# A change to a kernel

A Trainium2 kernel in raw Bass. Each change is traced through the code before it is run; then its result is given, and at the end why.

## The inputs

From the reference program:

~~~python
D_MODEL = 2048
BATCH = 1
SEQ = 512
DEPTH = 1
GMLP_CHUNK = 128
GMLP_GROUPS = 4
GMLP_GROUP_DIM = 128
GMLP_WIDTH = GMLP_GROUPS * GMLP_GROUP_DIM
DN_HEADS = 8
DN_HEAD_DIM = 128
DN_WIDTH = DN_HEADS * DN_HEAD_DIM
DN_CONV = 4
DN_CHUNK = 64
XA_HEADS = 4
XA_HEAD_DIM = 128
XA_WIDTH = XA_HEADS * XA_HEAD_DIM
N_MEM = 256
MIX_WIDTH = GMLP_WIDTH + DN_WIDTH + XA_WIDTH
EPS = 1e-6
SEG_WIDTHS = (GMLP_WIDTH, GMLP_WIDTH, GMLP_WIDTH,
              DN_WIDTH, DN_WIDTH, DN_WIDTH, DN_WIDTH, DN_HEADS, DN_HEADS,
              XA_WIDTH, XA_WIDTH)
IN_WIDTH = sum(SEG_WIDTHS)
SPLIT_POINTS = tuple(sum(SEG_WIDTHS[:i + 1]) for i in range(len(SEG_WIDTHS) - 1))
CHUNK = 64
Q_BLOCK = 128
HEAD_DIM = 128
D_MIX = D_MODEL
D_SB = D_MIX // 2
D_CH = D_MIX - D_SB
N_HEADS_SB = D_SB // HEAD_DIM
N_HEADS_CH = D_CH // HEAD_DIM
LEFT_CHUNKS = 8
BAND = LEFT_CHUNKS + 1
REL_CLIP = 256
N_REL = REL_CLIP + CHUNK
D_IN = 4 * D_SB + 4 * D_CH
NORM_EPS = 1e-6
NEG_BIG = -1e30
def setup_inputs(seed=0):
    out = dict(first_inputs(seed))
    for name, value in second_inputs(seed + 1).items():
        if name != "x":
            out[name + "_2"] = value
    return out
def setup_inputs(seed=0):
    import zlib
    import numpy as np
    out = dict(_drawn_inputs(seed))
    spreads = {}
    factors = {'gmlp_ln_g': 4.169,
     'gmlp_ln_b': 3.996,
     'gmlp_bs': 3.055,
     'mem_norm_g': 8.0,
     'norm_g_2': 6.546,
     'q_norm_g_2': 8.0,
     'k_norm_g_2': 8.0,
     'rel_bias_2': 8.0}
    for name, (base, spread) in spreads.items():
        noise = np.random.default_rng([zlib.crc32(name.encode()), seed]).standard_normal(out[name].shape)
        drawn = base * np.exp(spread * noise) if base else spread * noise
        out[name] = __import__('jax').numpy.asarray(drawn.astype(out[name].dtype))
    for name, factor in factors.items():
        out[name] = (out[name] * factor).astype(out[name].dtype)
    return out
~~~

## The kernel

This version passes the check below. Parts that the changes do not touch are left out, as marked.

~~~python
from contextlib import ExitStack
import numpy as np
import concourse.bass as bass
from concourse import mybir
P = 128
S = 512
D = 2048
KT = D // P
NB = S // P
EPS = 1e-6
SCALE = float(P) ** -0.5
NEG = -1e30
GM, DN, XA, MEM = 4, 8, 4, 256
# ... lines 14 to 19 left out
U_DN = U_X + 2 * XA
U_ZU = U_DN + 4 * DN
U_O1 = U_ZU + 2 * GM
U_D2 = U_O1 + KT
U_O2 = U_D2 + 8 * DN
U_END = U_O2 + KT
# ... lines 26 to 33 left out
C_LN, C_MEM, C_FIN, C_LN2 = 0, KT, 2 * KT, 3 * KT
# ... lines 35 to 39 left out
C_ALL = C_EVEN + LEVELS
# ... lines 41 to 47 left out
        self.eng, self.sem, self.base, self.n = eng, sem, 0, 0
# ... lines 49 to 58 left out
def build(nc, w, w_ab, xT, memT, rows_in, consts, negatives, params, ws_t, bs_b, ln_rows, rel, x1_dram, rows_dram, outT):
    with ExitStack() as ctx:
# ... lines 61 to 65 left out
        raw = [sb(f"raw{i}", [P, KT * P]) for i in range(2)]
        w_hi = [sb(f"w_hi{i}", [P, KT * P], F32R) for i in range(2)]
        w_lo = [sb(f"w_lo{i}", [P, KT * P], F32R) for i in range(2)]
# ... lines 69 to 78 left out
        par = sb("par", [P, C_ALL])
# ... lines 80 to 85 left out
        bank = [ctx.enter_context(nc.psum_tensor(f"gemm{i}", [P, S], F32)) for i in range(2)]
        pb = [ctx.enter_context(nc.psum_tensor(f"pb{i}", [P, S], F32)) for i in range(6)]
# ... lines 88 to 90 left out
        Y, E, SS, SQ = tl(0), tl(1), tl(2), tl(3)
# ... lines 92 to 108 left out
        LB, SPB, WB = (scratch[:, i * S:i * S + NB * (NB + 1) // 2 * P] for i in (9, 12, 15))
# ... lines 110 to 117 left out
        MEMRAW, XR = tl(4, 8), tl(15)
# ... lines 119 to 136 left out
        AB = 2 * DN
        def pair(a, two):
            return a.rearrange("p (r two t) -> p r two t", two=2, t=P)[:, :, two, :]
        def turned(a):
            return pair(a, 1)[:, :, ::-1]
# ... lines 142 to 148 left out
        def bits(base, k):
            return par[:, base + k:base + k + 1]
# ... lines 151 to 155 left out
        def v3(a):
            return a.rearrange("p (c t) -> p c t", t=P)
        UP = [0, 512, 896, 1152]
        UN = [S - P * b for b in range(NB)]
# ... lines 160 to 169 stand in the diff
            dn_y dn_sig dn_s dn_sq dn_sl dn_ss dn_r dn_n
            rows_t rows_out rows_in eg kb dec_in dec_e kk at ai tp kbg m_lvl y_ps yt u_ps u_sb w_ps xy
            ks_ps vd vn_ps vn o_ps s_ps st o_sq o_sl o_ss o_r qg
# ... lines 173 to 179 stand in the diff
        @block.sync
        def _(sp):
            def load(u, slot):
                sp.dma_start(raw[slot][:, :], w[u]).then_inc(sem[f"w_in{slot}"], 16)
            def piece(u, f, n=1):
                c = slice(f * S, (f + n) * S)
                return sp.dma_start(raw[u][:, c], w[u][:, c])
            def mem(k, n, done):
                m = slice(k * MEM, (k + n) * MEM)
                sp.dma_start(MEMRAW[:, m], memT[:, m]).then_inc(sem[done], 16)
            piece(0, 0).then_inc(sem["early_in0"], 16)
            mem(0, 2, "par_in")
            mem(2, 2, "mem_in1")
            for f in (1, 2, 3):
                piece(0, f).then_inc(sem[f"early_in{f}"], 16)
            piece(1, 0).then_inc(sem["next_in"], 16)
            mem(4, 4, "mem_in2")
            piece(1, 1, 3).then_inc(sem["w_in1"], 16)
            mem(8, 4, "mem_in3")
            for u in (2, 3):
                sp.wait_ge(sem["hi"], 4 * (u - 1))
                sp.wait_ge(sem["lo"], 4 * (u - 1))
                load(u, u % 2)
                if u == 2:
                    mem(12, 4, "mem_in4")
            with sp.Fori(1, U_END // 2 - 1) as i:
                for slot in range(2):
                    sp.wait_ge(sem["hi"], 8 * i + 4 * slot + 4)
                    sp.wait_ge(sem["lo"], 8 * i + 4 * slot + 4)
                    load(2 * i + 2 + slot, slot)
            sp.wait_ge(sem["evac"], U_O2 + KT)
            sp.dma_start(outT[KT - 1], blk(OUTS, NB, NB)).then_inc(sem["par_in"], 16)
            sp.wait_ge(sem["par_in"], 48)
        @block.gpsimd
        def _(pool):
            def rows(h):
                for j, row in enumerate((GROW, BROW)):
                    pool.dma_start(row.rearrange("p (c t) -> p c t", t=P), rows_dram[j].rearrange("(c h) t -> h c t", h=DN)[h].partition_broadcast(P))\
# ... lines 218 to 221 left out
            def x_rows(i):
                if i >= 2:
                    pool.wait_ge(sem["row_sq"], i - 1)
# ... lines 225 to 229 left out
            pool.dma_start(WAB, w_ab).then_inc(sem["wab_in"], 16)
# ... lines 231 to 249 left out
            for j in range(2):
                for q in range(NB):
                    t = slice(q * 32, (q + 1) * 32)
# ... lines 253 to 256 left out
            def head(h, last=False):
                pool.wait_ge(sem["at"], h + 1)
                for k in range(LEVELS):
                    if k >= 2:
                        pool.wait_ge(sem["xy"], LEVELS * h + k - 1)
                    nc.gpsimd.tensor_tensor(v3(blk(ML, NB * (k % 2), 2)), pair(AT, 0),
                                            C[f"level{k}"].rearrange("p (c t) -> p c t", c=1).broadcast_to([P, 2, P]),
# ... lines 264 to 270 left out
            with pool.Fori(0, DN - 1) as h:
# ... lines 272 to 277 left out
            with pool.Fori(0, KT // 2 - 1) as i:
# ... lines 279 to 285 left out
            pool.wait_ge(sem["o1_r12"], 1)
            pool.dma_start(BIAS, rel[0]).then_inc(sem["b_bias"], 16)
            with pool.Fori(1, DN) as h:
                pool.wait_ge(sem["b_add"], NB * h)
                pool.dma_start(BIAS, rel[h]).then_inc(sem["b_bias"], 16)
            pool.wait_ge(sem["mixed"], M1 + 2 * DN)
            for s in range(2):
# ... lines 293 to 298 stand in the diff
            pool.wait_ge(sem["evac"], U_O2 + KT - 1)
            pool.dma_start(outT[KT - 2], blk(OUTS, 0, NB)).then_inc(sem["o2_st0"], 16)
            for s in range(2):
                pool.wait_ge(sem[f"o2_st{s}"], 8 * KT - 16 * s)
        @block.scalar
        def _(act):
            st = Steps(act, sem["act_steps"])
            A = nc.scalar.activation
            def hi(u, slot, mid=None):
                act.wait_ge(sem[f"w_in{slot}"], 8 * u + 8 * slot)
                act.wait_ge(sem["unit"], u - 1)
                for q in range(4):
                    c = slice(q * S, (q + 1) * S)
                    A(w_hi[slot][:, c], raw[slot][:, c], ACT.Copy).then_inc(sem["hi"], 1)
                    if mid and q == 0:
                        mid()
            def sigmoid(ready, n, done):
                act.wait_ge(sem[ready], n)
                st.then(A(E, SS, ACT.Exp, scale=-1.0))
                st.then(A(E, E, ACT.Ln, bias=1.0))
                A(E, E, ACT.Exp, scale=-1.0).then_inc(sem[done], 1)
# ... lines 320 to 322 left out
            def rsqrt(dst, src, scale, ready, n, done):
                act.wait_ge(sem[ready], n)
                st.then(A(dst, src, ACT.Ln, bias=eps[:, 0:1], scale=scale))
                A(dst, dst, ACT.Exp, scale=-0.5).then_inc(sem[done], 1)
            def operand_hi(k, n=S):
                t = bass.ds(k * n, n) if not isinstance(k, int) else slice(k * n, (k + 1) * n)
                A(act_hi[:, t], big[:, t], ACT.Copy).then_inc(sem["act_hi"], 1)
            act.preload_act_table_set("natural_log_exp_and_others")
            act.dma_start(par[:, :], params).then_inc(sem["par_in"], 16)
            act.wait_ge(sem["init"], 1)
            def piece(u, f):
                c = slice(f * S, (f + 1) * S)
                A(w_hi[u][:, c], raw[u][:, c], ACT.Copy).then_inc(sem["hi"], 1)
            def mem_hi(k0, n, done, at=16):
                act.wait_ge(sem[done], at)
                for k in range(k0, k0 + n):
                    A(memory(k)[:, 0:MEM], MEMRAW[:, k * MEM:(k + 1) * MEM], ACT.Copy,
                      scale=par[:, C_MEM + k:C_MEM + k + 1]).then_inc(sem["act_hi"], 1)
# ... lines 341 to 343 left out
            mem_hi(2, 2, "mem_in1")
# ... lines 345 to 347 left out
            act.wait_ge(sem["next_in"], 16)
            piece(1, 0)
            mem_hi(4, 4, "mem_in2")
# ... lines 351 to 353 left out
            hi(2, 0, lambda: mem_hi(8, 4, "mem_in3"))
            def row_squares(i):
                t = ROW_ORDER[i]
                act.wait_ge(sem[f"slot_in{i % 2}"], 16 * (i // 2) + 16)
                A(ROWS[i % 2], ROWS[i % 2], ACT.Square, accum_out=RCOL[:, t:t + 1]).then_inc(sem["row_sq"], 1)
            def row_scales(t0, t1, n):
                act.wait_ge(sem["row_sq"], n)
                r = RCOL[:, t0:t1]
                st.then(A(r, r, ACT.Ln, bias=eps[:, 0:1], scale=1.0 / D))
                st.then(A(r, r, ACT.Exp, scale=-0.5))
                for t in range(t0, t1):
                    ins = A(blk(DIAG, t), C["ident"], ACT.Copy, scale=RCOL[:, t:t + 1])
                ins.then_inc(sem["diag"], 1)
            def x_hi(i0, i1):
                for i in range(i0, i1):
# ... lines 369 to 371 left out
                    A(act_hi[:, k * S:(k + 1) * S], big[:, k * S:(k + 1) * S], ACT.Copy,
                      scale=par[:, C_LN + k:C_LN + k + 1]).then_inc(sem["act_hi"], 1)
            hi(3, 1, lambda: mem_hi(12, 4, "mem_in4"))
            hi(4, 0)
            x_hi(0, 2)
            hi(5, 1)
            x_hi(2, 4)
            hi(6, 0)
            row_squares(0)
            hi(7, 1)
            x_hi(4, 6)
            hi(U_V, 0)
            row_squares(1)
            x_hi(6, 8)
            hi(U_V + 1, 1)
# ... lines 387 to 391 left out
            hi(U_V + 2, 0)
            x_hi(12, KT)
            act.wait_ge(sem["x_ps"], 1)
            A(XR, pb[1][:, :], ACT.Copy).then_inc(sem["x_r"], 1)
            act.wait_ge(sem["consts_in"], 64)
            A(sums[:, :], SUMS_IN, ACT.Copy)
            for i in range(XT, MT + XT):
# ... lines 399 to 405 stand in the diff
            A(gate["beta"][:, :], gate["beta"][:, :], ACT.Exp, scale=-1.0).then_inc(sem["ab_act"], 1)
            hi(U_X, U_X % 2)
            act.wait_ge(sem["ab_gc"], 1)
            A(gate["egl"][:, :], gate["a"][:, :], ACT.Exp)
            A(gate["ekd"][:, :], gate["t"][:, :], ACT.Exp).then_inc(sem["ab_e"], 1)
            def gelu(u, n):
# ... lines 412 to 414 left out
                st.then(A(E, SQ, ACT.Exp, scale=-GELU_SLOPE))
                st.then(A(E, E, ACT.Ln, bias=1.0))
                A(E, E, ACT.Exp, scale=-1.0).then_inc(sem["ge_sig"], 1)
            def v_in(c):
# ... lines 419 to 422 left out
                A(blk(GV, NB * c, NB), chunk_bank[c][:, :], ACT.Copy, scale=RCOL[:, MT + c:MT + c + 1]).then_inc(sem["evac"], 1)
# ... lines 424 to 426 left out
            def v_sig(c):
                e = blk(VTOK, NB * c, NB)
                act.wait_ge(sem["ge_t"], c + 1)
                st.then(A(e, e, ACT.Exp, scale=-GELU_SLOPE))
                st.then(A(e, e, ACT.Ln, bias=1.0))
                A(e, e, ACT.Exp, scale=-1.0).then_inc(sem["ge_sig"], 1)
            def v_var(c):
# ... lines 434 to 436 left out
                st.then(A(r, r, ACT.Ln, bias=eps[:, 0:1], scale=1.0 / (GM * P)))
                A(r, r, ACT.Exp, scale=-0.5).then_inc(sem["ln_r"], 1)
# ... lines 439 to 445 left out
            hi(U_X + 1, (U_X + 1) % 2)
# ... lines 447 to 449 left out
            with act.Fori(0, XA) as i:
                st.enter(i, 2)
                hi(2 * i + U_X + 2, U_X % 2)
                for b in range(2):
                    act.wait_ge(sem["x_max"], 2 * i + b + 1)
                    for c in (2 * b, 2 * b + 1):
                        m = slice((c % 2) * MEM, (c % 2 + 1) * MEM)
# ... lines 457 to 460 left out
                A(v3(MVH), head_values(i), ACT.Copy).then_inc(sem["x_pt"], 1)
                for b in range(2):
                    act.wait_ge(sem["x_tp"], 2 * i + b + 1)
                    A(XPH[:, b * S:(b + 1) * S], pb[2 + b][:, :], ACT.Copy).then_inc(sem["x_pt"], 1)
                hi(2 * i + U_X + 3, (U_X + 1) % 2)
# ... lines 466 to 474 left out
            def level(h, k):
                if k == LEVELS - 1:
                    act.wait_ge(sem["y_ps"], h + 1)
                    A(YI, pb[4][:, :], ACT.Copy)
                act.wait_ge(sem["u_ps"], (LEVELS - 1) * h + k)
                if k < LEVELS - 1:
                    A(UI[:, 0:P], pb[2][:, 0:P], ACT.Copy).then_inc(sem["u_sb"], 1)
                else:
                    A(UI[:, 0:P], pb[2][:, 0:P], ACT.Copy, scale=bits(C_ODD, k))
                    A(UI[:, P:2 * P], pb[2][:, 0:P], ACT.Copy, scale=bits(C_EVEN, k)).then_inc(sem["u_sb"], 1)
            def new_value(h, c):
                act.wait_ge(sem["vn_ps"], NB * h + c + 1)
                A(VN, pb[1][:, 0:P], ACT.Copy).then_inc(sem["vn"], 1)
# ... lines 488 to 491 left out
            def dn_hi(h, j):
                hi(4 * h + (U_DN + j + 2), (U_DN + j) % 2)
            def q_or_k(h, j, p=None):
# ... lines 495 to 501 left out
                squares(NSH, SQ, SS, "dn_sq")
# ... lines 503 to 521 left out
            def z_unit(g):
                hi(2 * g + (U_ZU + 2), U_ZU % 2)
# ... lines 524 to 573 left out
            st.then(A(E, SQ, ACT.Exp, scale=-GELU_SLOPE))
            st.then(A(E, E, ACT.Ln, bias=1.0))
            A(E, E, ACT.Exp, scale=-1.0).then_inc(sem["ge_sig"], 1)
            hi(U_O1 + 1, (U_O1 + 1) % 2)
            act.wait_ge(sem["gated"], GM)
            operand_hi(KT - 1)
            def o1_squares(k):
                def at(n):
                    return bass.ds(n, 1) if not isinstance(n, int) else slice(n, n + 1)
# ... lines 583 to 586 left out
                A(SS, x1, ACT.Square, scale=par[:, at(k + C_FIN)]).then_inc(sem["o1_sq"], 1)
            with act.Fori(0, KT // 2 - 1) as i:
                for j in range(2):
                    o1_squares(2 * i + j)
                    hi(2 * i + (U_O1 + j + 2), (U_O1 + j) % 2)
            o1_squares(KT - 2)
            hi(U_D2, U_D2 % 2)
            def x1_hi(k):
                t = slice(k * S, (k + 1) * S)
                A(act_hi[:, t], big[:, t], ACT.Copy, scale=g2[:, k:k + 1]).then_inc(sem["act_hi"], 1)
# ... lines 597 to 606 left out
            hi(U_D2 + 1, (U_D2 + 1) % 2)
            rsqrt(R1, pb[0][:, :], 1.0 / D, "o1_ss", 1, "o1_r1")
            rsqrt(R12, R12, 1.0 / D, "o1_t", 1, "o1_r2")
            def d2_head(h, last=False):
                u = 8 * h + U_D2
                def next_hi(j):
                    hi(u + j + 2, (U_D2 + j) % 2)
                for j in range(3):
                    next_hi(j)
                    if j < 2:
                        act.wait_ge(sem["evac"], u + (j + 1))
                        A([QH, KH][j], [QA, KA][j], ACT.Copy).then_inc(sem["a_hi"], 1)
                for i, c in enumerate(reversed(range(NB))):
# ... lines 620 to 622 left out
                    st.then(A(lb, lb, ACT.Exp, scale=-1.0))
# ... lines 624 to 630 left out
                for b in range(NB):
                    act.wait_ge(sem["a_tp"], NB * h + b + 1)
                    A(WBH[:, UP[b]:UP[b] + UN[b]], pb[b][:, 0:UN[b]], ACT.Copy).then_inc(sem["a_wh"], 1)
                for j in range(2):
# ... lines 635 to 640 left out
                    A([QH, KH][j], [QB, KBN][j], ACT.Copy).then_inc(sem["b_hi"], 1)
# ... lines 642 to 647 left out
                A(VTH, pb[4][:, :], ACT.Copy).then_inc(sem["b_vh"], 1)
# ... lines 649 to 652 left out
                for b in range(NB):
                    act.wait_ge(sem["b_tp"], NB * h + b + 1)
                    A(PTH[:, UP[b]:UP[b] + UN[b]], pb[b][:, 0:UN[b]], ACT.Copy).then_inc(sem["b_pt"], 1)
# ... lines 656 to 662 left out
                if last:
                    act.wait_ge(sem["unit"], U_O2)
# ... lines 665 to 667 left out
            with act.Fori(0, DN - 1) as h:
# ... lines 669 to 671 left out
            d2_head(DN - 1, True)
            act.wait_ge(sem["mixed"], M1 + 2 * DN)
            operand_hi(KT - 1)
            with act.Fori(0, KT // 2 - 1) as i:
# ... lines 676 to 681 stand in the diff
            V = nc.vector
            def lo(u, slot, quarters=range(4)):
                for q in quarters:
                    dve.wait_ge(sem["hi"], 4 * u + (q + 1))
                    c = slice(q * S, (q + 1) * S)
                    V.tensor_tensor(w_lo[slot][:, c], raw[slot][:, c], w_hi[slot][:, c].bitcast(F32), ALU.subtract)\
                        .then_inc(sem["lo"], 1)
            def unit(u):
                dve.wait_ge(sem["unit"], u + 1)
            def operand_lo(k, before):
                t = bass.ds(k * S, S) if not isinstance(k, int) else slice(k * S, (k + 1) * S)
                dve.wait_ge(sem["act_hi"], k + (before + 1))
                V.tensor_tensor(act_lo[:, t], big[:, t], act_hi[:, t].bitcast(F32), ALU.subtract).then_inc(sem["act_lo"], 1)
            def chunks(mask):
                return mask.rearrange("p (c t) -> p c t", c=1).broadcast_to([P, NB, P])
            V.memset(eps[:, :], EPS).then_inc(sem["init"], 1)
            V.memset(WARM, 0.0).then_inc(sem["init"], 1)
            for u in range(4):
                lo(u, u % 2, (0,))
                for k in range(4 * u, 4 * u + 4):
                    dve.wait_ge(sem["act_hi"], k + 1)
                    V.scalar_tensor_tensor(memory(k)[:, MEM:S], MEMRAW[:, k * MEM:(k + 1) * MEM],
                                           par[:, C_MEM + k:C_MEM + k + 1], memory(k)[:, 0:MEM].bitcast(F32),
                                           ALU.mult, ALU.subtract).then_inc(sem["act_lo"], 1)
                lo(u, u % 2, (1, 2, 3))
            V.tensor_tensor(g2[:, :], par[:, C_FIN:C_FIN + KT], par[:, C_LN2:C_LN2 + KT], ALU.mult)
            def x_low(i):
                k = X_ORDER[i]
                t = slice(k * S, (k + 1) * S)
                dve.wait_ge(sem["act_hi"], KT + i + 1)
                V.scalar_tensor_tensor(act_lo[:, t], big[:, t], par[:, C_LN + k:C_LN + k + 1], act_hi[:, t].bitcast(F32),
                                       ALU.mult, ALU.subtract).then_inc(sem["act_lo"], 1)
            def mem_out(quad):
                for f in range(4):
                    if f < 3:
                        dve.wait_ge(sem["m_ps"], 3 * quad + f + 1)
# ... lines 718 to 720 left out
                    dst = (MVF if f % 2 else MK)[:, n * MEM:(n + 1) * MEM]
                    V.tensor_reduce(dst, mem_bank[4 * quad + f][:, :].rearrange("p (h m) -> p m h", m=MEM), AX, ALU.add)\
                        .then_inc(sem["evac"], 1)
            lo(4, 0)
# ... lines 725 to 731 stand in the diff
            lo(6, 0)
            x_low(2)
            x_low(3)
            lo(7, 1)
            x_low(4)
            x_low(5)
            lo(U_V, 0)
            mem_out(1)
            lo(U_V + 1, 1)
            for i in range(6, 12):
                x_low(i)
            lo(U_V + 2, 0)
            for i in range(12, KT):
                x_low(i)
# ... lines 746 to 752 stand in the diff
            bias8 = par[:, C_DT:C_DT + DN].rearrange("p (c h) -> p c h", c=1).broadcast_to([P, NB, DN])
            both = Y[:, 0:NB * 2 * DN].rearrange("p (c f) -> p c f", f=AB)
            st.then(V.tensor_reduce(both, pb[0][:, :].rearrange("p (c x f) -> p c f x", c=NB, f=32)[:, :, 0:AB, :], AX, ALU.add))
# ... lines 756 to 762 stand in the diff
            a8 = small[:, 0:DN].rearrange("p (c h) -> p c h", c=1).broadcast_to([P, NB, DN])
            V.scalar_tensor_tensor(gv["g"], gv["a"], -1.0, a8, ALU.mult, ALU.mult).then_inc(sem["ab_g"], 1)
            dve.wait_ge(sem["ab_act"], 3)
            st.then(V.tensor_scalar(gate["beta"][:, :], gate["beta"][:, :], 1.0, None, ALU.add))
            st.then(V.reciprocal(gate["beta"][:, :], gate["beta"][:, :]))
            dve.wait_ge(sem["ab_cum"], 1)
            n = NB * DN
            V.tensor_copy(gate["gc"][:, :], pb[0][:, 0:n])
            st.then(V.tensor_copy(gate["a"][:, :], pb[0][:, n:2 * n]))
            V.tensor_tensor(gate["t"][:, :], gate["a"][:, :], gate["gc"][:, :], ALU.subtract).then_inc(sem["ab_gc"], 1)
            dve.wait_ge(sem["ab_e"], 1)
            for j, name in enumerate(("gc", "beta")):
                V.transpose(gate_rows[:, j * 32:(j + 1) * 32], gate[name][:, :]).then_inc(sem["rows_t"], 1)
            def gelu(u, slot, n, dst, mid=None):
                unit(u)
                V.tensor_tensor(Y, bank[slot][:, :], XR, ALU.mult).then_inc(sem["evac"], 1)
                dve.wait_ge(sem["ge_sq"], n)
                st.then(V.tensor_scalar(SQ, SQ, GELU_CUBE, 1.0, ALU.mult, ALU.add))
# ... lines 781 to 786 left out
            def silu(u, slot, ready, done, n, dst):
                unit(u)
                V.tensor_tensor(dst, bank[slot][:, :], XR, ALU.mult).then_inc(sem["evac"], 1)
                dve.wait_ge(sem["evac"], u + 1)
                V.tensor_scalar(SS, dst, SILU_FLOOR, None, ALU.max).then_inc(sem[ready], 1)
                dve.wait_ge(sem[done], n)
                st.then(V.tensor_tensor(dst, dst, E, ALU.mult))
            def v_poly(c):
                y, t = blk(GV, NB * c, NB), blk(VTOK, NB * c, NB)
                dve.wait_ge(sem["ge_sq"], c + 1)
                st.then(V.tensor_scalar(t, t, GELU_CUBE, 1.0, ALU.mult, ALU.add))
                st.then(V.tensor_tensor(t, t, y, ALU.mult))
                V.tensor_scalar(t, t, SILU_FLOOR / GELU_SLOPE, None, ALU.max).then_inc(sem["ge_t"], 1)
            def v_mean(c):
# ... lines 801 to 803 left out
                st.then(V.tensor_reduce(mean, y, AX, ALU.add))
                V.tensor_scalar(mean, mean, -1.0 / (GM * P), None, ALU.mult).then_inc(sem["ln_s"], 1)
            def v_norm(c):
                y = blk(GV, NB * c, NB)
                dve.wait_ge(sem["ln_r"], c + 1)
                st.then(V.scalar_tensor_tensor(y, y, stat[:, c:c + 1], LNG, ALU.add, ALU.mult))
                V.scalar_tensor_tensor(blk(VTOK, NB * c, NB), y, stat[:, NB + c:NB + c + 1], LNB, ALU.mult, ALU.add)\
                    .then_inc(sem["ln_v"], 1)
            dve.wait_ge(sem["x_ps"], 3)
            V.tensor_tensor(MK.rearrange("p (h m) -> p h m", m=MEM), MK.rearrange("p (h m) -> p h m", m=MEM),
                            bank[0][:, 0:MEM].rearrange("p (h m) -> p h m", h=1).broadcast_to([P, XA, MEM]), ALU.mult)
# ... lines 815 to 818 left out
            lo(U_X, U_X % 2)
# ... lines 820 to 825 left out
            lo(U_X + 1, (U_X + 1) % 2)
            v_mean(2)
            with dve.Fori(0, XA) as i:
# ... lines 829 to 831 left out
                V.scalar_tensor_tensor(CQ, bank[U_X % 2][:, :], SCALE, XR, ALU.mult, ALU.mult).then_inc(sem["evac"], 1)
                lo(u + 2, U_X % 2)
# ... lines 834 to 840 left out
                V.tensor_tensor(pm, pm, small[:, 4:8].rearrange("p (c m) -> p c m", m=1).broadcast_to([P, NB, MEM]),
# ... lines 842 to 844 left out
                for b in range(2):
                    t = slice(b * S, (b + 1) * S)
                    dve.wait_ge(sem["x_pt"], 3 * i + b + 2)
                    V.tensor_tensor(XPL[:, t], pb[2 + b][:, :], XPH[:, t].bitcast(F32), ALU.subtract).then_inc(sem["x_ptl"], 1)
                lo(u + 3, (U_X + 1) % 2)
# ... lines 850 to 859 left out
            def dn_lo(h, j, quarters=range(4)):
                lo(4 * h + (U_DN + j + 2), (U_DN + j) % 2, quarters)
            def conv(h, j, tensor):
                u0 = U_DN + j
                u = 4 * h + u0
# ... lines 865 to 867 left out
                V.tensor_tensor(SS, bank[u0 % 2][:, :], XR, ALU.mult).then_inc(sem["evac"], 1)
                dve.wait_ge(sem["evac"], u + 1)
                def tap(k):
                    return par[:, bass.ds(12 * h + (C_CONV + 4 * tensor + k), 1)]
                st.then(V.tensor_scalar(Y, SS, tap(3), None, ALU.mult))
                for k in (2, 1, 0):
                    st.then(V.scalar_tensor_tensor(Y[:, 3 - k:], SS[:, :S - 3 + k], tap(k), Y[:, 3 - k:], ALU.mult, ALU.add))
                V.tensor_scalar(SS, Y, SILU_FLOOR, None, ALU.max).then_inc(sem["dn_y"], 1)
            def q_or_k(h, j, p=None, mid=None):
# ... lines 877 to 881 left out
                V.tensor_tensor(SS, Y, E, ALU.mult).then_inc(sem["dn_s"], 1)
# ... lines 883 to 895 left out
                scale = SCALE if j == 0 else 1.0
# ... lines 897 to 899 left out
            def z_of_head(h, p=None):
                u0 = U_DN + 2
# ... lines 902 to 904 left out
                V.tensor_tensor(Y, bank[u0 % 2][:, :], XR, ALU.mult).then_inc(sem["evac"], 1)
                dve.wait_ge(sem["evac"], u + 1)
                V.tensor_scalar(SS, Y, SILU_FLOOR, None, ALU.max).then_inc(sem["dn_y"], 1)
# ... lines 908 to 921 left out
                V.tensor_tensor(pair(AT, 0), pair(AT, 0), pair(AT, 1), ALU.add).then_inc(sem["at"], 1)
# ... lines 923 to 930 left out
            def v_of_head(h, p=None):
# ... lines 932 to 936 left out
                V.tensor_tensor(pair(VT, 1), turned(Y), turned(E), ALU.mult).then_inc(sem["dn_n"], 1)
# ... lines 938 to 945 left out
            def z_unit(g, between=None):
                u0 = U_ZU
                u = 2 * g + u0
                unit(u)
                V.tensor_tensor(GZ, bank[u0 % 2][:, :], XR, ALU.mult).then_inc(sem["evac"], 1)
                dve.wait_ge(sem["evac"], u + 1)
                V.tensor_scalar(SS, GZ, SILU_FLOOR, None, ALU.max).then_inc(sem["z_y"], 1)
# ... lines 953 to 958 left out
            def u_unit(g, mid=None):
                u0 = U_ZU + 1
# ... lines 961 to 987 left out
            def level(h, k):
# ... lines 989 to 1001 left out
                if k < LEVELS - 1:
                    V.tensor_tensor(packed(XIE, k + 1), blocks(k + 1, 1, 0), blocks(k + 1, 0, 1), ALU.add).then_inc(sem["xy"], 1)
# ... lines 1004 to 1011 left out
            def recurrence(h, lo_part, keys=None):
                for c in range(NB):
# ... lines 1014 to 1025 left out
                    else:
                        V.scalar_tensor_tensor(ST, ST, gate["egl"][:, bass.ds(h + DN * c, 1)], pb[3][:, 0:P],
                                               ALU.mult, ALU.add).then_inc(sem["st"], 1)
# ... lines 1029 to 1032 left out
            def head_out(h):
# ... lines 1034 to 1037 left out
                V.tensor_tensor(pair(out, 1), turned(OSQ), pair(SZ, 1), ALU.mult).then_inc(sem["mixed"], 1)
# ... lines 1039 to 1084 left out
            def x1_tile(i, j):
                u0 = U_O1 + j
# ... lines 1087 to 1090 left out
                V.tensor_tensor(x1, bank[u0 % 2][:, :], blk(XIN, NB * j, NB), ALU.add).then_inc(sem["evac"], 1)
            def x1_sums(n):
# ... lines 1093 to 1095 left out
                V.tensor_tensor(ACC2, ACC2, SS, ALU.add).then_inc(sem["o1_acc"], 1)
# ... lines 1097 to 1115 left out
            lo(U_D2 + 1, (U_D2 + 1) % 2)
# ... lines 1117 to 1124 left out
            def d2_head(h, last=False):
                u = 8 * h + U_D2
                def slot(j):
                    return (U_D2 + j) % 2
                def next_lo(j):
                    lo(u + j + 2, slot(j))
                def gate_in(j, dst):
                    unit(u + j)
                    V.tensor_tensor(dst, bank[slot(j)][:, :], R12, ALU.mult).then_inc(sem["evac"], 1)
                    dve.wait_ge(sem["evac"], u + (j + 1))
                    V.tensor_scalar(SS, dst, SILU_FLOOR, None, ALU.max).then_inc(sem["g_y"], 1)
# ... lines 1136 to 1138 left out
                for j, dst in enumerate((QA, KA, VA)):
                    unit(u + j)
                    V.scalar_tensor_tensor(dst, bank[slot(j)][:, :], SCALE if j == 0 else 1.0, R12, ALU.mult, ALU.mult)\
# ... lines 1142 to 1149 left out
                for i, c in enumerate(reversed(range(NB))):
                    t = slice(DO[c], DO[c] + DNN[c])
                    own = slice(DO[c] + DNN[c] - P, DO[c] + DNN[c])
                    dve.wait_ge(sem["a_l"], NB * h + i + 1)
                    st.then(V.scalar_tensor_tensor(SPB[:, t], pb[c][:, 0:DNN[c]], 0.0, LB[:, t], ALU.max, ALU.add))
                    st.then(V.tensor_tensor(SPB[:, own], SPB[:, own], C["strict"], ALU.mult))
                    sp = SPB[:, t][:, ::-1]
                    st.then(V.tensor_tensor_scan(LB[:, t][:, ::-1], sp, sp, 0.0, ALU.add, ALU.max))
                    st.then(V.tensor_tensor(WB[:, t], pb[c][:, 0:DNN[c]], LB[:, t], ALU.subtract))
                    V.scalar_tensor_tensor(WB[:, own], WB[:, own], 0.0, C["hide"], ALU.min, ALU.add).then_inc(sem["a_x"], 1)
                gate_in(3, SGA)
                next_lo(3)
                for b in range(NB):
                    t = slice(UP[b], UP[b] + UN[b])
# ... lines 1164 to 1166 left out
                for j in range(2):
                    unit(u + 4 + j)
                    V.tensor_tensor(Y, bank[slot(4 + j)][:, :], R12, ALU.mult).then_inc(sem["evac"], 1)
                    dve.wait_ge(sem["b_sq"], 2 * h + j + 1)
                    V.tensor_tensor(FOLD, SQ[0:H, :], E[0:H, :], ALU.add)
                    st.then(V.tensor_tensor(SQ[0:H, :], SQ[0:H, :], E[0:H, :], ALU.add))
# ... lines 1173 to 1179 left out
                    if j == 0:
                        st.then(V.tensor_scalar(QB, Y, par[:, C_QG:C_QG + 1], SCALE, ALU.mult, ALU.mult))
                        V.tensor_tensor(QB, QB, E, ALU.mult).then_inc(sem["b_n"], 1)
                    else:
                        V.scalar_tensor_tensor(KBN, Y, par[:, C_KG:C_KG + 1], E, ALU.mult, ALU.mult).then_inc(sem["b_n"], 1)
# ... lines 1185 to 1189 left out
                for c in range(NB):
                    pc = PB[:, DO[c]:DO[c] + DNN[c]]
                    dve.wait_ge(sem["b_sc"], NB * h + c + 1)
                    V.tensor_tensor(pc, pb[c][:, 0:DNN[c]], BIAS[:, S - DNN[c]:S], ALU.add).then_inc(sem["b_add"], 1)
# ... lines 1194 to 1196 left out
                V.tensor_tensor(VBT, bank[slot(6)][:, :], R12, ALU.mult).then_inc(sem["evac"], 1)
# ... lines 1198 to 1208 left out
                for b in range(NB):
                    t = slice(UP[b], UP[b] + UN[b])
# ... lines 1211 to 1225 left out
                if last:
                    for k in range(12, KT - 1):
                        operand_lo(k, 4 * KT)
                    lo(U_O2 + 1, (U_O2 + 1) % 2, (0, 1))
                    operand_lo(KT - 1, 4 * KT)
                    lo(U_O2 + 1, (U_O2 + 1) % 2, (2, 3))
                else:
                    next_lo(7)
            with dve.Fori(0, DN - 1) as h:
                st.enter(h, 1 + 4 * NB + 1 + 1 + NB + 2 + 2)
# ... lines 1236 to 1246 stand in the diff
                    .then_inc(sem["o2_xf"], 1)
                dve.wait_ge(sem["o2_xf"], n)
                unit(2 * i + u0)
                V.tensor_tensor(blk(OUTS, NB * j, NB), bank[u0 % 2][:, :], X2, ALU.add)\
                    .then_inc(sem["evac"], 1)
            for j in range(2):
                out_tile(0, j)
            with dve.Fori(1, KT // 2 - 1) as i:
                for j in range(2):
                    dve.wait_ge(sem[f"o2_st{j}"], 16 * i)
# ... lines 1257 to 1263 stand in the diff
                return nc.tensor.matmul(out, a, b, start=start, stop=stop, skip_group_check=skip)
            def tp(out, a):
                return nc.tensor.transpose(out, a, C["ident"])
            def mm3(out, a, b, i, cols):
                mm(out, blk(a[0], i), b[0][:, cols], True, False)
                mm(out, blk(a[0], i), b[1][:, cols], False, False)
                return mm(out, blk(a[1], i), b[0][:, cols], False, True)
            def gemm(u, slot, k0=0, k1=KT, before=None, free=False):
                out = bank[slot][:, :]
                if k0 == 0:
                    pe.wait_ge(sem["evac"], u - 1)
                for k in range(k0, k1):
                    if k % 4 == 0:
                        pe.wait_ge(sem["hi"], 4 * u + (k // 4 + 1))
                        pe.wait_ge(sem["lo"], 4 * u + (k // 4 + 1))
                    if before is not None:
                        pe.wait_ge(sem["act_hi"], before + k + 1)
                        pe.wait_ge(sem["act_lo"], before + k + 1)
                    ah, al = act_hi[:, k * S:(k + 1) * S], act_lo[:, k * S:(k + 1) * S]
                    wh, wl = w_hi[slot][:, k * P:(k + 1) * P], w_lo[slot][:, k * P:(k + 1) * P]
                    mm(out, wh, ah, k == 0, False)
                    mm(out, wh, al, False, False)
                    ins = mm(out, wl, ah, False, k == KT - 1)
                    if free and k in (3, 7, 11):
                        ins.then_inc(sem["tiles"], 1)
                if k1 == KT:
                    ins.then_inc(sem["unit"], 1)
            def mem_block(u):
                quad, q = divmod(u, 4)
                slot = u % 2
                for f in range(4):
                    out = mem_bank[4 * quad + f]
                    pe.wait_ge(sem["hi"], 4 * u + f + 1)
                    pe.wait_ge(sem["lo"], 4 * u + f + 1)
                    for k in range(4 * q, 4 * q + 4):
# ... lines 1299 to 1301 left out
                        c = slice(f * S + (k - 4 * q) * P, f * S + (k - 4 * q + 1) * P)
                        mm(out[:, :], w_hi[slot][:, c], m[:, :], k == 0, False)
                        ins = mm(out[:, MEM:2 * MEM], w_lo[slot][:, c], m[:, 0:MEM], False, k == KT - 1)
                    if q == 3 and f < 3:
                        ins.then_inc(sem["m_ps"], 1)
                ins.then_inc(sem["unit"], 1)
            pe.wait_ge(sem["init"], 2)
# ... lines 1309 to 1312 left out
            def v_gemm(j, quarters, chunks=range(NB)):
                u = U_V + j
                slot = u % 2
                for q in quarters:
                    pe.wait_ge(sem["hi"], 4 * u + q + 1)
                    pe.wait_ge(sem["lo"], 4 * u + q + 1)
                    pe.wait_ge(sem["act_hi"], KT + 4 * j + q + 1)
                    pe.wait_ge(sem["act_lo"], KT + 4 * j + q + 1)
                    f = slice(q * S, (q + 1) * S)
                    for c in chunks:
                        t = slice(X_ORDER[4 * j + q] * S + c * P, X_ORDER[4 * j + q] * S + (c + 1) * P)
                        out = chunk_bank[c][:, :]
                        mm(out, act_hi[:, t], w_hi[slot][:, f], j == 0 and q == 0, False)
                        mm(out, act_hi[:, t], w_lo[slot][:, f], False, False)
# ... lines 1327 to 1333 stand in the diff
                    for j in range(4):
                        k = 4 * g + j
                        ins = mm(pb[0][32 * j:32 * j + AB, :], WAB[:, k * AB:(k + 1) * AB],
                                 big[:, k * S:(k + 1) * S], g == 0, g == KT // 4 - 1)
                ins.then_inc(sem["ab_mm"], 1)
# ... lines 1339 to 1346 left out
            pe.wait_ge(sem["diag"], 1)
            mm(pb[1][:, :], C["ones"], DIAG[:, MT * P:(MT + XT) * P]).then_inc(sem["x_ps"], 1)
            ab_gemm()
            v_gemm(2, [0, 1])
            pe.wait_ge(sem["x_r"], 1)
# ... lines 1352 to 1358 stand in the diff
            pe.wait_ge(sem["diag"], 2)
            mm(bank[0][:, 0:MEM], C["ones"], DIAG[:, 0:MT * P]).then_inc(sem["x_ps"], 1)
            v_gemm(2, [2, 3]).then_inc(sem["unit"], 1)
            pe.wait_ge(sem["ab_g"], 1)
            n = NB * DN
            for two, upto in ((0, C["tri_from"]), (1, C["tri_to"])):
                mm(pb[0][:, 0:n].rearrange("p (r two h) -> p r two h", two=2, h=DN)[:, :, two, :], upto,
                   gate["g"][:, :].rearrange("p (r two h) -> p r two h", two=2, h=DN)[:, :, two, :])
            mm(pb[0][:, n:2 * n], C["ones"], gate["g"][:, :]).then_inc(sem["ab_cum"], 1)
            for c in range(NB):
                ins = v_gemm(GM - 1, range(4), [c])
                ins.then_inc(sem["v_ps" if c < NB - 1 else "unit"], 1)
            pe.wait_ge(sem["sp_w"], 1)
            with pe.Fori(0, XA) as i:
                u = 2 * i + U_X
                z = (U_X + 1) % 2
                gemm(u, U_X % 2)
                gemm(u + 1, z, 0, 4)
# ... lines 1377 to 1381 left out
                gemm(u + 1, z, 4, 10)
# ... lines 1383 to 1387 left out
                gemm(u + 1, z, 10, KT)
                pe.wait_ge(sem["x_ptl"], 2 * i + 2)
                for b in range(2):
                    t = slice(b * S, (b + 1) * S)
# ... lines 1392 to 1399 left out
            def dn_gemm(h, j, k0, k1):
                gemm(4 * h + (U_DN + j), (U_DN + j) % 2, k0, k1)
# ... lines 1402 to 1442 left out
            def level_w(h, k):
                pe.wait_ge(sem["u_sb"], (LEVELS - 1) * h + k)
                if k < LEVELS - 1:
                    pe.wait_ge(sem["yt"], (LEVELS - 2) * h + k)
                    for r in range(2):
                        half = slice(r * H, (r + 1) * H)
                        ins = mm(pb[3][:, half], blk(YI, r), UI[:, half])
                else:
                    for c in range(NB):
                        r, half = c // 2, slice(c * H, (c + 1) * H)
# ... lines 1453 to 1532 left out
            with pe.Fori(1, DN) as h:
                beside(lambda j, k0, k1: dn_gemm(h, j, k0, k1), h - 1, h)
            beside(lambda j, k0, k1: gemm(U_ZU + j, (U_ZU + j) % 2, k0, k1), DN - 1, late=3)
            gemm(U_ZU + GM, U_ZU % 2, 0, 3)
            out_sum(DN - 1)
            gemm(U_ZU + GM, U_ZU % 2, 3, KT)
            for u in range(U_ZU + GM + 1, U_O1):
                gemm(u, u % 2, free=u == U_O1 - 1)
            def projection(u0, before, pairs, free):
                for j in range(2):
                    gemm(u0 + j, (u0 + j) % 2, before=before if j == 0 else None)
                with pe.Fori(1, pairs - 1) as i:
                    for j in range(2):
                        gemm(2 * i + (u0 + j), (u0 + j) % 2)
                for j in range(2):
                    u = u0 + 2 * pairs - 2 + j
                    gemm(u, u % 2, free=free and j == 1)
            projection(U_O1, 2 * KT, KT // 2, True)
            gemm(U_D2, U_D2 % 2, 0, 12, before=3 * KT)
# ... lines 1552 to 1554 left out
            gemm(U_D2, U_D2 % 2, 12, KT, before=3 * KT)
            def d2_head(h):
                u = 8 * h + U_D2
                def d2(j, k0=0, k1=KT):
                    gemm(u + j, (U_D2 + j) % 2, k0, k1, free=j == 7)
                def scores(c, q, k):
                    if c == 0:
                        return mm(pb[c][:, 0:P], blk(q, c), blk(k, c))
                    return mm3(pb[c][:, 0:DNN[c]], (QH, QL), (KH, KL), c, slice(0, DNN[c]))
                def values(hi_part, low_part):
                    for b in range(NB):
                        t, out = slice(UP[b], UP[b] + UN[b]), pb[4][:, b * P:S]
# ... lines 1567 to 1614 left out
                d2(7, 10)
                pe.wait_ge(sem["b_vtok"], h + 1)
                pe.wait_ge(sem["b_ptl"], NB * h + NB)
                values(PTH, PTL).then_inc(sem["b_o"], 1)
            with pe.Fori(0, DN - 1) as h:
# ... lines 1620 to 1626 stand in the diff
    odd = np.arange(P)[:, None] >> np.arange(LEVELS)[None, :] & 1
    return -odd.astype(np.float32), odd.astype(np.float32) - 1
def constants():
    j, i = np.meshgrid(np.arange(P), np.arange(P), indexing="ij")
    m = {"ident": i == j, "ones": i >= 0, "tri_from": i >= j, "tri_to": i <= j,
# ... lines 1632 to 1635 left out
def kernel(**inputs):
# ... lines 1637 to 1656 left out
    assert w.shape[0] == U_END
# ... lines 1658 to 1660 left out
    params = np.concatenate([
        cols(f["ln_g"][0]), cols(f["mem_norm_g"][0]), cols(f["final_g"]), cols(f["norm_g_2"][0]),
        conv, cols(f["dn_norm_g"][0]), cols(f["q_norm_g_2"][0]),
        cols(f["k_norm_g_2"][0]), np.broadcast_to(f["dn_a_log"][0], (P, DN)), np.broadcast_to(f["dn_dt_bias"][0], (P, DN)), *row_bits()],
# ... lines 1665 to 1667 left out
    arrays = {
# ... lines 1669 to 1677 left out
        "bs_b": np.broadcast_to(f["gmlp_bs"][0].reshape(1, GM * P), (P, GM * P)),
        "ln_rows": np.broadcast_to(np.concatenate([f["gmlp_ln_g"][0], f["gmlp_ln_b"][0]])[None, :], (P, 2 * gm)),
# ... lines 1680 to 1690 left out
~~~

## The check

Each version is built for the chip and then run in the instruction-level simulator with its race detector on. The run must end, and the outputs must be finite and agree with the reference within bounds. A version can fail by a data race, a semaphore race, a deadlock, NaN or inf, wrong values, a read of memory that it has not written, or a refusal by the build. The simulator fills memory that was never written with NaN and refuses most reads of bytes that still belong to an earlier tile.

## Change 1, to the kernel above

~~~diff
--- before.py
+++ after.py
@@ -160,10 +160,10 @@
         DO = [0, 128, 384, 768]
         DNN = [P * (b + 1) for b in range(NB)]
         names = """consts_in cst_in par_in tile_in0 tile_in1 tile_in2 tile_in3 early_in0 early_in1 early_in2 early_in3 w_in0 w_in1 hi lo unit evac act_hi act_lo tiles
-            mem_in1 mem_in2 mem_in3 mem_in4 next_in m_ps wab_in wab ab_mm ab_sb row_sq diag x_ps x_r
+            mem_in1 mem_in2 mem_in3 mem_in4 next_in m_ps wab_in ab_dve ab_mm row_sq diag x_ps x_r
             mixed
             dve_steps act_steps
-            ab_ps ab_exp ab_act ab_g ab_cum ab_e ab_gc
+            ab_ps ab_act ab_g ab_cum ab_e ab_gc
             ge_sq ge_t ge_sig z_y z_sig
             v_ps ln_s ln_r ln_v sp_w sp_o gated
             x_sc x_max x_exp x_p x_tp x_pt x_ptl x_o xz_y xz_sig
@@ -173,7 +173,7 @@
             slot_in0 slot_in1 o1_sq o1_acc o1_st o1_ss o1_r1 o1_t o1_r2 o1_r12
             a_vps a_vtok a_hi a_lo a_z a_l a_x a_w a_tp a_wh a_wl a_o
             g_y g_sig b_sq b_sql b_hi b_lo b_ss b_r b_n b_vps b_vh b_vtok b_bias b_sc b_add b_max b_exp b_p b_tp b_pt b_ptl b_o
-            o2_x0 o2_x1 o2_xf o2_st0 o2_st1 init""".split()
+            o2_x0 o2_x1 o2_xf o2_st0 o2_st1 init rest0 rest1""".split()
         sem = {n: ctx.enter_context(nc.semaphore(n)) for n in names}
         gate_v = {n: t[:, :].rearrange("p (c h) -> p c h", h=DN) for n, t in gate.items()}
         block = ctx.enter_context(nc.Block())
@@ -293,6 +293,8 @@
                 pool.dma_start(blk(XIN, NB * s, NB), x1_dram[s]).then_inc(sem[f"o2_x{s}"], 16)
             with pool.Fori(0, KT // 2 - 1) as i:
                 for s in range(2):
+                    pool.wait_ge(sem["lo"], 8 * i + (4 * (U_O2 + s + 3)))
+                    pool.dma_start(w_lo[s][:, :], w[2 * i + (U_O2 + s + 2)], accum_op=ALU.add).then_inc(sem[f"rest{s}"], 16)
                     pool.wait_ge(sem["evac"], 2 * i + (U_O2 + s + 1))
                     pool.dma_start(outT[2 * i + s], blk(OUTS, NB * s, NB)).then_inc(sem[f"o2_st{s}"], 16)
                     pool.dma_start(blk(XIN, NB * s, NB), x1_dram[2 * i + s + 2]).then_inc(sem[f"o2_x{s}"], 16)
@@ -399,7 +401,7 @@
                 row_squares(i)
             row_scales(0, MT, MT + XT)
             hi(U_V + 3, 1)
-            act.wait_ge(sem["ab_exp"], 1)
+            act.wait_ge(sem["ab_dve"], 3)
             st.then(A(gate["t"][:, :], gate["t"][:, :], ACT.Exp, scale=-1.0))
             A(gate["t"][:, :], gate["t"][:, :], ACT.Ln, bias=1.0).then_inc(sem["ab_act"], 1)
             A(small[:, 0:DN], par[:, C_ALOG:C_ALOG + DN], ACT.Exp).then_inc(sem["ab_act"], 1)
@@ -676,6 +678,9 @@
                 for j in range(2):
                     u0 = U_O2 + j
                     hi(2 * i + u0 + 2, u0 % 2)
+                    for q in range(4):
+                        c = slice(q * S, (q + 1) * S)
+                        A(w_lo[j][:, c], raw[j][:, c], ACT.Copy, scale=-1.0).then_inc(sem["lo"], 1)
         @block.vector
         def _(dve):
             st = Steps(dve, sem["dve_steps"])
@@ -725,7 +730,7 @@
             mem_out(0)
             dve.wait_ge(sem["wab_in"], 16)
             ab = WAB.rearrange("p (k j) -> p k j", j=AB)
-            V.tensor_tensor(ab, ab, par[:, C_LN:C_LN + KT].rearrange("p (k j) -> p k j", j=1).broadcast_to([P, KT, AB]), ALU.mult)                .then_inc(sem["wab"], 1)
+            V.tensor_tensor(ab, ab, par[:, C_LN:C_LN + KT].rearrange("p (k j) -> p k j", j=1).broadcast_to([P, KT, AB]), ALU.mult)                .then_inc(sem["ab_dve"], 1)
             lo(5, 1)
             x_low(0)
             x_low(1)
@@ -746,7 +751,7 @@
             dve.wait_ge(sem["ab_mm"], 1)
             dve.wait_ge(sem["x_r"], 1)
             V.tensor_tensor(pair(SS, 0), pair(pb[0][:, :], 0), pair(XR, 0), ALU.mult)
-            V.tensor_tensor(pair(SS, 1), turned(pb[0][:, :]), turned(XR), ALU.mult).then_inc(sem["ab_sb"], 1)
+            V.tensor_tensor(pair(SS, 1), turned(pb[0][:, :]), turned(XR), ALU.mult).then_inc(sem["ab_dve"], 1)
             lo(U_V + 3, 1)
             dve.wait_ge(sem["ab_ps"], 1)
             gv = gate_v
@@ -756,7 +761,7 @@
             V.tensor_scalar(gv["beta"], both[:, :, DN:2 * DN], SILU_FLOOR, None, ALU.max)
             st.then(V.tensor_tensor(gv["a"], both[:, :, 0:DN], bias8, ALU.add))
             st.then(V.tensor_scalar(gv["g"], gv["a"], -1.0, None, ALU.mult))
-            V.tensor_tensor(gv["t"], gv["a"], gv["g"], ALU.max).then_inc(sem["ab_exp"], 1)
+            V.tensor_tensor(gv["t"], gv["a"], gv["g"], ALU.max).then_inc(sem["ab_dve"], 1)
             dve.wait_ge(sem["ab_act"], 1)
             st.then(V.scalar_tensor_tensor(gate["a"][:, :], gate["a"][:, :], 0.0, gate["t"][:, :], ALU.max, ALU.add))
             dve.wait_ge(sem["ab_act"], 2)
@@ -1236,11 +1241,9 @@
                 d2_head(h)
                 st.leave(DN - 1)
             d2_head(DN - 1, True)
-            def out_tile(i, j, more=True):
+            def out_tile(i, j):
                 u0 = U_O2 + j
                 n = 2 * i + j + 1
-                if more:
-                    lo(2 * i + u0 + 2, u0 % 2)
                 dve.wait_ge(sem[f"o2_x{j}"], 16 * i + 16)
                 dve.wait_ge(sem["evac"], 2 * i + u0)
                 V.scalar_tensor_tensor(X2, blk(XIN, NB * j, NB), par[:, bass.ds(2 * i + j + C_FIN, 1)], R1, ALU.mult, ALU.mult)\
@@ -1257,7 +1260,7 @@
                     out_tile(i, j)
             for j in range(2):
                 dve.wait_ge(sem[f"o2_st{j}"], 16 * (KT // 2 - 1))
-                out_tile(KT // 2 - 1, j, False)
+                out_tile(KT // 2 - 1, j)
         @block.tensor
         def _(pe):
             def mm(out, a, b, start=True, stop=True, skip=False):
@@ -1327,7 +1330,7 @@
                         ins = mm(out, act_lo[:, t], w_hi[slot][:, f], False, j == GM - 1 and q == 3)
                 return ins
             def ab_gemm():
-                pe.wait_ge(sem["wab"], 1)
+                pe.wait_ge(sem["ab_dve"], 1)
                 pe.wait_ge(sem["evac"], 6)
                 for g in range(KT // 4):
                     pe.wait_ge(sem[f"tile_in{g}"], 16)
@@ -1352,7 +1355,7 @@
             for n in range(XA):
                 ins = tp(pb[1][:, n * P:(n + 1) * P], MVF[:, n * MEM + P:(n + 1) * MEM])
             ins.then_inc(sem["x_ps"], 1)
-            pe.wait_ge(sem["ab_sb"], 1)
+            pe.wait_ge(sem["ab_dve"], 2)
             for c in range(NB):
                 ins = tp(pb[0][:, c * P:(c + 1) * P], blk(SS, c))
             ins.then_inc(sem["ab_ps"], 1)
@@ -1620,7 +1623,12 @@
                 d2_head(h)
                 gemm(8 * h + (U_D2 + 8), U_D2 % 2)
             d2_head(DN - 1)
-            projection(U_O2, 4 * KT, KT // 2, False)
+            for j in range(2):
+                gemm(U_O2 + j, j, before=4 * KT if j == 0 else None)
+            with pe.Fori(1, KT // 2) as i:
+                for j in range(2):
+                    pe.wait_ge(sem[f"rest{j}"], 16 * i)
+                    gemm(2 * i + (U_O2 + j), j)
 def negatives():
     return np.concatenate([-np.tril(np.ones((P, P), np.float32)), -np.ones((P, P), np.float32)], axis=1)
 def row_bits():
~~~

### Trace

1. Hunks in order.
- Names: `wab`, `ab_sb` and `ab_exp` go and `ab_dve` replaces them; `rest0` and `rest1` are new. That is three out and three in, so the semaphore count is unchanged.
- Pool, final Fori: waits on `lo`, then an accumulating DMA `w_lo[s] += w[2i+U_O2+s+2]`, which increments `rest{s}`.
- Scalar, gates: waits `ab_dve` 3.
- Scalar, final Fori: after each `hi`, four copies `w_lo[j] = -raw[j]`, each incrementing `lo`.
- Vector: three increments renamed to `ab_dve`; `out_tile` loses its `lo(...)` call and the `more` argument.
- Tensor: waits `ab_dve` 1 and 2; the last projection is written out, with `rest{j}` waits from i=1.

2. Does the merged `ab_dve` keep three separate events apart? All increments are on the vector queue, in program order: the WAB scaling (1), the turned SS product (2), the gate max (3). The second stands behind `dve.wait_ge(sem["ab_mm"], 1)`, which the tensor engine signals after its wait for 1. The third stands behind `ab_ps`, which is signalled after the wait for 2. The scalar engine wants all three. Vector is strict FIFO and no other engine increments the name, so values 1, 2 and 3 each have a single source. This part is closed.

3. Is the new arithmetic right? `w_hi` is raw rounded to F32R. `-raw` copied into `w_lo`, also F32R, gives -w_hi, and adding `w` of the same unit gives w - w_hi, the old residual. Unit indices: at i=0, j=0 scalar treats U_O2+2, and pool adds `w[U_O2+2]` into `w_lo[0]`. At i=6, s=1 both treat U_O2+15, which is U_END-1. The `hi(…, u0 % 2)` slot equals j only if U_O2 is even. U_END = U_O2+16, the sync loop covers units in pairs, and `gemm(…, j)` assumes the same; U_O2 = U_D2 + 64 and the other terms added after U_X are even as well. U_X itself rests on left-out lines, though `U_END // 2` pairing with `assert w.shape[0] == U_END` needs an even U_END.

4. Is the DMA legal? It is issued from gpsimd with `accum_op`. The Trainium skill's DMA page ties both accumulate and cast (an F32R destination casts) to SWDGE, so the issuing engine fits. It also warns that an accumulate beside another access to the same bytes loses writes. Pool waits `lo >= 8i + 4*(U_O2+s+3)`: for i=0, s=0 that is 4*(U_O2+3), the count after scalar's fourth copy for U_O2+2. Tensor then waits `rest0 >= 16` before gemm U_O2+2. Whether the builder takes accumulate and F32R together is not stated.

5. Are slots reused safely? Scalar's `hi(U_O2+2, 0)` waits `unit >= U_O2+1`, so gemm U_O2 has finished reading `w_lo[0]`. For U_O2+4 it waits `unit >= U_O2+3`, so gemm U_O2+2 is done, itself after rest0=16. The sync load of U_O2+4 into `raw[0]` waits `lo >= 4*(U_O2+3)`, which follows the negating copies if the count belongs to them. That "if" depends on who else increments `lo`.

6. Can anything wait for ever? Pool i=0 needs scalar's U_O2+2, which needs gemm U_O2. Then it needs `evac >= U_O2+1` from out_tile(0,0), whose XIN was loaded before the loop. Pool s=1 needs U_O2+3, hence gemm U_O2+1, hence `evac >= U_O2`. Tensor i=1 needs rest0=16, issued before any pool wait on later evacs. At i=6 pool makes rest 112, and tensor's last wait at i=7 is 16*7 = 112. No cycle.

7. Now the ownership of `lo`. Until U_O2+1 the vector engine makes every increment; from U_O2+2 scalar makes them. Is vector's last increment ordered before scalar's first? In the last head vector does `lo(U_O2+1, …, (0, 1))`, `operand_lo(KT - 1, 4 * KT)`, then `lo(U_O2+1, …, (2, 3))`. The last two increments bring the count from 4*U_O2+6 to 4*U_O2+8.

8. Scalar's waits before its first `lo` increment: `w_in0` for the load of U_O2+2, and `unit >= U_O2+1`. That load is issued by sync at `lo >= 4*(U_O2+1)`, which says nothing about unit U_O2+1. The unit count comes from gemm U_O2, which waits `lo` up to 4*U_O2+4 and `act_lo` up to 4*KT+16. The latter is vector's `operand_lo(KT-1)`, which stands before quarters 2 and 3. The `mixed` wait is earlier still. So scalar can go through gemm U_O2's completion to its own increments with no edge from vector's quarters 2 and 3.

9. Which waits are exposed? Gemm U_O2+1 at k=8 waits `lo >= 4*U_O2+7`, and at k=12 waits 4*U_O2+8. Vector's two quarters are meant, but two of scalar's negating copies of U_O2+2 also meet it, leaving `w_lo[1]` quarters 2 and 3 unfinished. Sync's load of U_O2+3 into `raw[1]` waits 4*(U_O2+2) = 4*U_O2+8 and has the same hole: it could overwrite raw that vector still reads. Pool's 4*(U_O2+3) loses its meaning likewise.

10. Was this ordered before? The removed `lo(2 * i + u0 + 2, u0 % 2)` ran on the vector queue, after quarters 2 and 3, so one FIFO made all counts. The removed call took that order away.

11. Would timing hide it? Vector has two 512-element subtractions left, while scalar first needs the end of gemm U_O2 and four hi copies, so vector usually wins. The values would then likely be right, but nothing enforces this, and the race detector looks at ordering.

12. Weighing: ab_dve, slot reuse, indices and rest counts hold; the F32R accumulate is a residual doubt for the build. The fault met first is the two unordered incrementers of `lo` at the handover from vector to scalar, with the raw[1]/w_lo[1] data races as its consequence. The forecast is a semaphore race.

Verdict before the run: it fails with a semaphore race (chance of passing: 24 in 100).

### Result

The version failed with a semaphore race.

~~~text
SemaphoreRace: Activation (I-1621) increments semaphore 114:lo from 568 to 569 and is not ordered after SP (I-7948)'s wait for it >= 568, which can be met by DVE (I-3735) (incremented it to 567), DVE (I-3737) (incremented it to 568) and also by DVE (I-3735) (incremented it to 567) and this update: on hardware the wait may pass after either.
~~~

## Trying a fix

Steps 7 to 9 found this: DVE's I-3735 and I-3737 make 567 and 568; Activation's first negating copy makes 569; SP waits for 568 = 4*(U_O2+2), so U_O2 is 140. Scalar must wait for 568 before its first increment, which also protects the gemm and pool waits.

~~~diff
--- before.py
+++ after.py
@@ -675,4 +675,5 @@
             act.wait_ge(sem["mixed"], M1 + 2 * DN)
             operand_hi(KT - 1)
+            act.wait_ge(sem["lo"], 4 * (U_O2 + 2))
             with act.Fori(0, KT // 2 - 1) as i:
                 for j in range(2):
~~~

The wait puts every scalar increment of lo after vector's last, and later ones share one queue. It stands behind operand_hi(KT - 1), which vector's operand_lo needs, and likely behind the left-out hi of U_O2+1, so no cycle is expected. The rest waits and slot reuse check out. The remaining risk is the F32R accumulating DMA, whose values the stopped run did not judge, or another race that this one hid. Chance of passing: 84 in 100.

The patched version passed the check.

The run confirms that with the added `act.wait_ge(sem["lo"], 4 * (U_O2 + 2))` the version builds, ends and agrees with the reference; it was not run on a chip. The patch cures the fault and gives up the overlap of `hi(U_O2+2)` with Vector's last quarters, since the wait stands before it. "Also protects the gemm and pool waits" says too much of Pool's first wait: with or without the patch, 572 needs at least four Scalar copies, because Vector stops at 568, so the copies that the accumulate needs are done. The "likely" about `hi` of U_O2+1 is a guess at left-out lines.

## Why change 1 failed

By the message's rule, a wait must not be reachable by different increments that nothing orders. An increment beyond a wait's count is safe when it is ordered after the wait, or after the increments that the wait counted; Scalar's first was ordered after neither.

Before the change, `lo(2 * i + u0 + 2, u0 % 2)` ran on the Vector queue, so one FIFO made every count. By the code a chip could be harmed too, with a wrong low part; not run.

The trace in hindsight. One clause is false: step 9 ends by saying that Pool's 4*(U_O2+3) loses its meaning. With U_O2 = 140, Vector's increments stop at 568, so 572 needs at least four of Scalar's, and its copies run in order; the fourth copy of U_O2+2 is always done when that wait passes. Steps 7 and 8 decided the case, and the load of U_O2+3 in step 9 is the blamed wait. Step 9's gemm waits are the same exposure, closed by the same added wait. The patched version keeps the F32R accumulate, so step 4's doubt is settled for the build and simulator. Step 3's even U_X and the Scalar lines that step 8 passes over rest on unprinted code; 568 in the message gives U_O2 = 140, which is even.

To carry over. When part of a producer's work moves to another engine but keeps incrementing the same semaphore, check at every wait near the handover that the new engine's increments beyond its count are ordered after that wait, or after the old engine's increments that it counts.
